# Two-layer transformer with mixers, squared-ReLU MLPs and a product-key expert layer

A Trainium2 kernel in Tile, and a series of changes to it. Each change is traced through the code, then its result is given.

The kernel carries 256 tokens of width 1024 as two tiles of 128 through an attention mixer and MLP, a convolution mixer and MLP, a second mixer, and a product-key expert layer. Weight slabs arrive by DMA, ScalarE rounds them to a high part, VectorE subtracts to get the low part, and `mm3` adds three TensorE products into one PSUM tile. PSUM is split into the tags `acc` and `wk`, four one-bank slots each. Semaphores follow from the tracked reads and writes of tiles, and a tile takes a slot at its first write, once one of its tag's slots is free. In the expert layer `Peer.run` interleaves routing, masks, gate matmuls and expert matmuls over 128 blocks, and `in_order` chains the instructions of four engines in the order in which the code issues them.

## The inputs

The reference program's inputs, by name, type and shape:

~~~text
x: float32 [1, 256, 1024]
c: float32 [1, 1024]
ctx: float32 [1, 256, 1024]
c_ctx: float32 [1024]
ada_w: float32 [2, 1024, 6144]
ada_b: float32 [2, 6144]
attn_w_in: float32 [1, 1024, 2304]
attn_w_out: float32 [1, 1024, 1024]
diff_lambda: float32 [1, 4, 64]
diff_subln_g: float32 [1, 128]
q_norm_g: float32 [1, 64]
k_norm_g: float32 [1, 64]
conv_w_in: float32 [1, 1024, 3072]
conv_w: float32 [1, 3, 1024]
conv_b: float32 [1, 1024]
conv_w_out: float32 [1, 1024, 1024]
mlp_w1: float32 [2, 1024, 4096]
mlp_w2: float32 [2, 4096, 1024]
ln_g: float32 [2, 2, 1024]
ln_b: float32 [2, 2, 1024]
mix_norm_g_2: float32 [1, 1024]
w_in_2: float32 [1, 1024, 6656]
ret_w_branch_2: float32 [1, 1024, 1024]
moba_q_gain_2: float32 [1, 64]
moba_k_gain_2: float32 [1, 64]
moba_w_branch_2: float32 [1, 512, 1024]
rel_bias_2: float32 [32, 8]
w_out_2: float32 [1, 1024, 1024]
ffn_norm_g_2: float32 [1, 1024]
peer_w_q_2: float32 [1, 1024, 2048]
peer_sub_keys_2: float32 [1, 8, 2, 128, 128]
peer_u_2: float32 [1, 16384, 1024]
peer_v_2: float32 [1, 16384, 1024]
~~~

## The kernel

This version passes the check below. Parts that the changes do not touch are left out, as marked.

~~~python
import math
from contextlib import ExitStack, contextmanager, nullcontext
import numpy as np
import concourse.bass as bass
import concourse.tile as tile
from concourse import mybir
F32 = mybir.dt.float32
F32R = mybir.dt.float32r
BF16 = mybir.dt.bfloat16
I32 = mybir.dt.int32
U32 = mybir.dt.uint32
AF = mybir.ActivationFunctionType
OP = mybir.AluOpType
AX = mybir.AxisListType
PSUM = bass.MemoryType.PSUM
DRAM = bass.MemoryType.DRAM
D = 1024
KD = 8
S = 256
NT = 2
HID = 4096
ALPHA = float(4 ** 0.25)
EPS = 1e-6
NEG = -1e30
GRID_W = 64
LAM_INIT = 0.8 - 0.6 * math.exp(0.0)
RECT = ((0, 1, 16), (1, 2, 8), (2, 4, 5), (4, 8, 3), (8, 16, 1))
NCAND = sum((b - a) * w for a, b, w in RECT)
TL = 384
RES = 2
ALAG = 2
LEAD = 2
EARLY = 32
SPARE = 1.6
RATE = 5
SLOW = 3
HOT, LAG = 10, 8
PE = mybir.EngineType.PE
ORDERED = (mybir.EngineType.Activation, mybir.EngineType.DVE, mybir.EngineType.Pool, PE)
ORDER0 = ((0, 1), (0, 2), (0, 3), (1, 0), (1, 1), (1, 2), (1, 3), (0, 4), (0, 5), (0, 6), (0, 7))
def shape_constants():
# ... lines 42 to 73 left out
    sel[:, 0, 0] = sel[:, 1, 1] = 1.0
    return {"k_sel": sel.reshape(128, 2), "k_tabs": np.ascontiguousarray(tabs.astype(f)), "k_dec": dec, "k_causal": causal, "k_oh": oh, "k_ident": ident,
            "k_iota": iota}
class Net:
    def __init__(self, tc, ins, out, dbg):
        self.tc, self.nc, self.i, self.out, self.dbg = tc, tc.nc, ins, out, dbg
        self.bg = []
        self.n, self.pace, self.credit = 0, 1.2, 0.0
        self.normed = None
        self.ahead = {}
        self.mod, self.gate, self.loose = {}, {}, set()
    def name(self, p):
        self.n += 1
        return f"{p}{self.n}"
    def dump(self, key, ap):
        if self.dbg and key in self.dbg:
            self.nc.sync.dma_start(self.dbg[key], ap)
    def tick(self):
        self.credit += self.pace
        while self.credit >= 1.0:
            self.credit -= 1.0
            if self.bg and next(self.bg[0], 0) is None:
                self.bg.pop(0)
    def finish(self, g):
        for _ in g:
            pass
        if g in self.bg:
            self.bg.remove(g)
    def mm3(self, ps, a, b, ak, bk, start, stop):
        nc = self.nc
        nc.tensor.matmul(ps, ak(a[0]), bk(b[0]), start=start, stop=False, skip_group_check=True)
        nc.tensor.matmul(ps, ak(a[0]), bk(b[1]), start=False, stop=False, skip_group_check=True)
        self.last = nc.tensor.matmul(ps, ak(a[1]), bk(b[0]), start=False, stop=stop, skip_group_check=True)
    def slab(self, src, k0, c0, w=512, pool=None, early=False):
        if (src.tensor.name, k0, c0) in self.ahead:
            return self.ahead.pop((src.tensor.name, k0, c0))
        nc = self.nc
        if not early:
            self.tick()
        raw = self.raw.tile([128, 2, 512], F32, name="raw")
        nc.sync.dma_start(raw[:, :, :w], src[k0 * 128:(k0 + 2) * 128, c0:c0 + w].rearrange("(k p) n -> p k n", p=128))
        pool = pool or self.wsp
        hi = pool.tile([128, 2, 512], F32R, name="whi")
        lo = pool.tile([128, 2, 512], F32R, name="wlo")
        after = None if early else self.normed
        with self.tc.issue_after(after.ins) if after else nullcontext():
            self.high = nc.scalar.activation(hi[:, :, :w], raw[:, :, :w], AF.Copy)
        self.low = nc.vector.tensor_tensor(lo[:, :, :w], raw[:, :, :w], hi[:, :, :w].bitcast(F32), op=OP.subtract)
        return hi, lo
    def split(self, full, hi, lo):
        self.rounded = self.nc.scalar.activation(hi, full, AF.Copy)
        return self.nc.vector.tensor_tensor(lo, full, hi.bitcast(F32), op=OP.subtract)
    def acc(self):
        return self.ps.tile([128, 512], F32, name="acc", bufs=4)
    def wk(self):
        return self.ps.tile([128, 512], F32, name="wk", bufs=4)
    def rsqrt(self, x, n):
        nc = self.nc
        p = self.sm
        t = p.tile([128, 16], I32, name="rs_i")
        y = p.tile([128, 16], F32, name="rs_y", bufs=8)
        z = p.tile([128, 16], F32, name="rs_z")
# ... lines 136 to 142 left out
    def rsqrt_of_sum(self, ss):
        nc = self.nc
        v = self.sm.tile([128, 1], F32, name="rv_v")
        nc.vector.tensor_scalar(v, ss, -4.0 / D, -4.0 * EPS, op0=OP.mult, op1=OP.add)
        y = self.sm.tile([128, 1], F32, name="rv_y")
        z = self.sm.tile([128, 1], F32, name="rv_z")
        q = self.sm.tile([128, 1], F32, name="rv_q")
# ... lines 150 to 152 left out
        o = self.sm.tile([128, 1], F32, name="rv_o", bufs=6)
        nc.vector.scalar_tensor_tensor(o, z, 3.0, y, op0=OP.add, op1=OP.mult)
        return o
    def rms(self, src):
        nc = self.nc
        j = self.wd.tile([128, D], BF16, name="junk", bufs=1)
        ss = self.sm.tile([128, 1], F32, name="rms_s")
        nc.scalar.activation(j, src, AF.Square, accum_out=ss)
        return self.rsqrt_of_sum(ss)
    def transpose_in(self, src, t, hT, A=None, B=None, kd=KD):
        nc = self.nc
        sl = slice(t * 128, (t + 1) * 128)
        for g in range(kd // 4):
            ks = slice(g * 4, g * 4 + 4)
            pair = isinstance(hT, tuple)
            full = self.wd.tile([128, 4, 128], F32, name="full", bufs=3) if pair else hT[:, ks, sl]
            p = self.wk()
            for k in range(4):
                nc.tensor.transpose(p[:, k * 128:(k + 1) * 128], src[:, (g * 4 + k) * 128:(g * 4 + k + 1) * 128],
                                    self.ident)
            if A is None:
                nc.vector.tensor_copy(full, p.rearrange("p (k n) -> p k n", k=4))
            else:
                for k in range(4):
                    kk = g * 4 + k
                    pk = p[:, k * 128:(k + 1) * 128]
                    if k % 2:
                        self.shifted = nc.scalar.activation(full[:, k, :], pk, AF.Identity, scale=A[:, kk:kk + 1],
                                                            bias=0.0 if B is None else B[:, kk:kk + 1])
                    elif B is None:
                        ins = nc.vector.tensor_scalar(full[:, k, :], pk, A[:, kk:kk + 1], None, op0=OP.mult)
                    else:
                        nc.vector.tensor_scalar(full[:, k, :], pk, A[:, kk:kk + 1], B[:, kk:kk + 1],
                                                op0=OP.mult, op1=OP.add)
            if pair:
                ins = self.split(full, hT[0][:, ks, sl], hT[1][:, ks, sl])
        return ins
    def hT(self):
        x = self.hp.tile([128, 2, KD, S], F32R, name="hT", bufs=2)
        self.both = x
        return x[:, 0], x[:, 1]
    def x8(self, shape, dt=F32):
        return self.xp.tile(shape, dt, name="x8", bufs=3)
    def bcast(self, src, off, n=D, name="gb", pool=None, bufs=2):
        g = (pool or self.wd).tile([128, n], F32, name=name, bufs=bufs)
        self.nc.gpsimd.dma_start(g, bass.AP(tensor=src.tensor, offset=src.offset + off, ap=[[0, 128], [1, n]]))
        return g
    def lin_T(self, src, c0, n, acts, k=KD, skew=(), last=None, early=()):
        for c in range(0, n, 512):
            w = min(512, n - c)
            slabs = {}
            for p0 in range(0, len(acts), 2):
                pair = acts[p0:p0 + 2]
                ps = [self.acc() for _ in pair]
                for k0 in range(0, k, 2):
                    if k0 not in slabs:
                        slabs[k0] = self.slab(src, k0, c0 + c, w, last if c + 512 >= n else None, c // 512 in early)
                order = [(k0, x) for k0 in range(0, k, 2) for x in range(len(pair))]
                if c // 512 in skew:
                    order.sort(key=lambda o: o[1])
                for k0, x in order:
                    h, t = pair[x]
                    s = slice(t * 128, (t + 1) * 128)
                    for m in range(2):
                        kk = k0 + m
                        self.mm3(ps[x][:, :w], h, slabs[k0], lambda a: a[:, kk, s], lambda b: b[:, m, :w],
                                 kk == 0, kk == k - 1)
                    if k0 + 2 == k:
                        yield (h, t), c // 512, ps[x]
    def lin_by_tile(self, src, h, pool, n=None):
        slabs = {}
        for t in range(NT):
            for c in range(2):
                ps = self.acc()
                for k0 in range(0, KD, 2):
                    if t == 0:
                        slabs[c, k0] = self.slab(src, k0, c * 512, pool=pool if (c if n is None else len(slabs) < n) else None)
                    for kk in (k0, k0 + 1):
                        self.mm3(ps, h, slabs[c, k0], lambda a: a[:, kk, t * 128:(t + 1) * 128],
                                 lambda b: b[:, kk - k0, :], kk == 0, kk == KD - 1)
                yield t, c, ps
    def lin_2(self, both, src, c0):
        ps = [self.wk().rearrange("p (a t) -> p a t", a=2) for _ in range(4)]
        for k0 in range(0, KD, 2):
            hi, lo = self.slab(src, k0, c0)
            for n in range(4):
                c = slice(n * 128, (n + 1) * 128)
                for m in range(2):
                    kk = k0 + m
                    self.nc.tensor.matmul(ps[n], hi[:, m, c], both[:, :, kk, :], start=(kk == 0), stop=False,
                                          skip_group_check=True)
                    self.last = self.nc.tensor.matmul(ps[n][:, 0, :], lo[:, m, c], both[:, 0, kk, :], start=False,
                                                      stop=(kk == KD - 1), skip_group_check=True)
        for n in range(4):
            yield n, ps[n]
    def lin_F(self, hT, src, c0, first=False):
        if first:
            for (h, t), c, ps in self.lin_T(src, c0, 512, [(hT, 0), (hT, 1)], skew=(0,), early=(0,)):
                o = self.wd.tile([128, 512], F32, name="mr", bufs=2)
                self.nc.scalar.activation(o, ps, AF.Copy)
                p = self.wk()
                for n in range(4):
                    self.nc.tensor.transpose(p[:, n * 128:(n + 1) * 128], o[:, n * 128:(n + 1) * 128], self.ident)
                yield slice(0, 4), slice(t * 128, (t + 1) * 128), p.rearrange("p (n t) -> p n t", n=4)
            return
        ps = [self.wk() for _ in range(2)]
        for k0 in range(0, KD, 2):
            sl = self.slab(src, k0, c0)
            for n in range(4):
                for m in range(2):
                    kk = k0 + m
                    self.mm3(ps[n // 2][:, (n % 2) * 256:(n % 2 + 1) * 256], sl, hT,
                             lambda b: b[:, m, n * 128:(n + 1) * 128], lambda a: a[:, kk, :],
                             kk == 0 and n % 2 == 0, kk == KD - 1)
        for n in range(2):
            yield slice(2 * n, 2 * n + 2), slice(0, S), ps[n].rearrange("p (n t) -> p n t", n=2)
    def ada_sums(self, l, g):
        nc = self.nc
        w, ab = self.i["ada_w"][l], self.i["ada_b"]
        self.mod[l, g] = t = self.cp.tile([128, 2, 8], F32, name=f"m{l}{g}")
        raw, stage, acc = {}, [], None
        def product(f, acc):
# ... lines 275 to 283 left out
            b = self.adp.tile([128, 512], F32, name="adab", bufs=1)[:, :256]
# ... lines 285 to 289 left out
            def gate():
                nc.vector.tensor_tensor(b, p[:, :256], b, op=OP.add)
                self.gate[l, g] = gt = self.dr.tile([D], F32, name=f"gate{l}{g}")
# ... lines 293 to 295 left out
        for n in range(2 * KD + 3):
# ... lines 297 to 304 left out
            if n < 2 * KD:
                f, k = divmod(n, KD)
                raw[n] = self.adp.tile([128, 1024], F32, name="adaw", bufs=3)
# ... lines 308 to 322 left out
    def ada_products(self, l, g):
# ... lines 324 to 326 left out
        b = self.adp.tile([128, 512], F32, name="adab", bufs=1)
# ... lines 328 to 334 left out
        for n in range(2 * KD + 1):
            if n < 2 * KD:
                k, f = divmod(n, 2)
                raw[n] = self.adp.tile([128, 1024], F32, name="adaw", bufs=3)
# ... lines 339 to 353 left out
        if g:
            gt = self.dr.tile([D], F32, name=f"gate{l}{g}")
# ... lines 356 to 360 left out
    def ada_fm(self, rows, name):
# ... lines 362 to 365 left out
        t = self.cp.tile([128, 2, 8], F32, name=name)
# ... lines 367 to 369 left out
    def add_norm(self, t, ps, gate):
        nc = self.nc
        r = self.wd.tile([128, D], F32, name="resid", bufs=RES)
        sm = self.sm.tile([128, 2], F32, name="ln_s")
# ... lines 374 to 378 left out
        nm = self.sm.tile([128, 1], F32, name="ln_m")
        nc.vector.scalar_tensor_tensor(nm, sm[:, 0:1], sm[:, 1:2], self.rD, op0=OP.add, op1=OP.mult)
        j = self.wd.tile([128, D], BF16, name="junk", bufs=1)
        ss = self.sm.tile([128, 1], F32, name="ln_q")
# ... lines 383 to 390 left out
    def affine_fm(self, gcol, bcol, sc, sh, name):
        nc = self.nc
        A = self.cp.tile([128, 8], F32, name=name + "A")
        B = self.cp.tile([128, 8], F32, name=name + "B")
# ... lines 395 to 398 left out
    def mlp(self, l, hT, done, vectors, then):
        nc = self.nc
        w1, w2 = self.i["mlp_w1"][l], self.i["mlp_w2"][l]
        acc, hids, both = {}, {}, self.both
        def up(j):
            hid = self.x8([128, 2, 4, S], F32R)
            hids[j] = (hid[:, 0], hid[:, 1])
            if j:
                for n, ps in self.lin_2(both, w1, j * 512):
                    if n % 2 == 0:
                        r = self.wd.tile([128, 512], F32, name="mr", bufs=2).rearrange("p (n t) -> p n t", n=2)
                    nc.scalar.activation(r[:, n % 2, :], ps[:, 1, :], AF.Copy)
                    nc.vector.tensor_tensor(r[:, n % 2, :], ps[:, 0, :], r[:, n % 2, :], op=OP.add)
                    if n % 2:
                        nc.vector.scalar_tensor_tensor(r, r, 0.0, r, op0=OP.max, op1=OP.mult)
                        self.split(r, hids[j][0][:, n - 1:n + 1, :], hids[j][1][:, n - 1:n + 1, :])
                return
            for bs, ts, ps in self.lin_F(hT, w1, 0, first=True):
                r = self.wd.tile([128, 512], F32, name="mr", bufs=2).rearrange("p (n t) -> p n t", n=ps.shape[1])
                nc.scalar.activation(r, ps, AF.Relu)
                nc.vector.tensor_tensor(r, r, r, op=OP.mult)
                self.split(r, hids[j][0][:, bs, ts], hids[j][1][:, bs, ts])
        def down(j, wx):
            if j == 0:
                acc.update({(c, t): self.acc() for t in range(NT) for c in range(2)})
            hid = hids.pop(j)
            slabs = {}
            if j < 7:
                order = [(k0, c, t) for k0 in (0, 2) for c in range(2) for t in range(NT)]
            else:
                order = [(k0, c, t) for t in range(NT) for c in range(2) for k0 in (0, 2)]
            for k0, c, t in order:
                if (k0, c) not in slabs:
                    slabs[k0, c] = self.slab(w2, j * 4 + k0, c * 512, pool=wx)
                s = slice(t * 128, (t + 1) * 128)
                for m in range(2):
                    kk = k0 + m
                    self.mm3(acc[c, t], hid, slabs[k0, c], lambda a: a[:, kk, s], lambda b: b[:, m, :],
                             j == 0 and kk == 0, j == 7 and kk == 3)
                if j == 7 and k0 == 2 and c == 1:
                    done(t, (acc[0, t], acc[1, t]))
        with self.tc.tile_pool(name=f"wx{l}", bufs=4, reuse_waits="tile") as wx:
            up(0)
            for j in range(8):
                if j < 7:
                    up(j + 1)
                if j == 1:
                    vectors()
                if j == 7 and then:
                    src, c0 = then
                    for k0 in range(0, KD, 2):
                        self.ahead[src.tensor.name, k0, c0] = self.slab(src, k0, c0, early=True)
                down(j, wx)
def staggered(n, first, second, lag):
    held = {}
    for k in range(n + lag):
        if k < n:
            held[k] = first(k)
        if k >= lag:
            second(k - lag, held.pop(k - lag))
def rope_apply(net, z, nh, cosT, sinT, dst, halfview, rstd=None):
    nc = net.nc
    n = nh * 64
    t1 = net.wa.tile([128, 512], F32, name="rp1", bufs=1)
    t2 = net.wa.tile([128, 512], F32, name="rp2", bufs=1)
# ... lines 464 to 482 left out
def head_rms(net, z, nh, scale=None):
    nc = net.nc
    n = nh * 64
    j = net.wa.tile([128, 512], F32, name="rp1", bufs=1)
    nc.scalar.activation(j[:, :n], z, AF.Square, scale=1.0 if scale is None else scale)
    ss = net.sm.tile([128, 8], F32, name="hss")
# ... lines 489 to 493 left out
    return r
def trans4(net, src, dst, n=4, vector=False):
    nc = net.nc
    p = net.wk()
    for k in range(n):
        nc.tensor.transpose(p[:, k * 128:(k + 1) * 128], src[:, k * 128:(k + 1) * 128], net.ident)
    p = p[:, :n * 128].rearrange("p (k t) -> p k t", k=n)
    if vector:
        nc.vector.tensor_copy(dst, p)
    else:
        nc.scalar.activation(dst, p, AF.Copy)
def softmax_rows(net, sc, e):
    nc = net.nc
    m = net.sm.tile([128, 1], F32, name="smx")
    nc.vector.tensor_reduce(m, sc, axis=AX.X, op=OP.max, negate=True)
    ss = net.sm.tile([128, 1], F32, name="sms")
    net.exp = nc.scalar.activation(e, sc, AF.Exp, bias=m, accum_out=ss)
    r = net.sm.tile([128, 1], F32, name="smr")
    nc.vector.reciprocal(r, ss)
    return r
def start(net, hL, hC):
    nc, tc, i = net.nc, net.tc, net.i
    w = i["attn_w_in"][0]
    m00 = net.cp.tile([128, 2, KD, 2], F32, name="m00")
    acts = [(hC, 0), (hC, 1), (hL, 0), (hL, 1)]
    ps = [net.acc() for _ in acts]
    with tc.tile_pool(name="start", bufs=1, reuse_waits="tile") as st:
        bias = st.tile([128, 2, KD], F32, name="bias")
        nc.gpsimd.dma_start(bias, i["k_b00"])
        sel = st.tile([128, 2], F32, name="sel")
        nc.gpsimd.dma_start(sel, i["k_sel"])
        zero = st.tile([128, 512], BF16, name="zero")
# ... lines 526 to 533 left out
        def modulation(k):
# ... lines 535 to 537 left out
            a = st.tile([128, KD, 2, 128], F32, name="a00", bufs=3)
# ... lines 539 to 559 left out
            r = st.tile([128, 2, 128], F32, name="r00", bufs=2)
# ... lines 561 to 587 left out
def first_attention(net, hL, hC, kps):
    nc, tc, i = net.nc, net.tc, net.i
    w = i["attn_w_in"][0]
    with tc.tile_pool(name="at", bufs=1, reuse_waits="tile") as ap:
        net.wa = ap
        qA = net.wd.tile([128, 4, S], F32, name="gb", bufs=2)
        kA = net.x8([128, 4, 512])
        qB = net.wd.tile([128, 4, S], F32, name="gb", bufs=2)
        kB = ap.tile([128, 2, 512], F32, name="kB")
        vA = net.x8([128, 4, 512])
        vB = ap.tile([128, 4, 128], F32, name="vB")
# ... lines 599 to 601 left out
        lv = ap.tile([128, 4, 64], F32, name="lv")
        nc.gpsimd.dma_start(lv, bass.AP(tensor=i["diff_lambda"].tensor, offset=i["diff_lambda"].offset,
                                        ap=[[0, 128], [64, 4], [1, 64]]))
        gt = ap.tile([128, NT, 6, 64], F32, name="gt")
# ... lines 606 to 620 left out
        def qk_chunk(acts, dstq):
            for (h, t), ps in acts:
                o = net.wa.tile([128, 512], F32, name="qk_o", bufs=2)
# ... lines 624 to 634 left out
        lj = ap.tile([128, 64], F32, name="lj")
        ls = ap.tile([128, 2], F32, name="ls")
# ... lines 637 to 642 left out
        nlam = ap.tile([128, 1], F32, name="nlam")
# ... lines 644 to 646 left out
        def a_weights(t, only=None):
            s = slice(t * 128, (t + 1) * 128)
            ps = {}
            def scores(h):
                e = net.wd.tile([128, 2, 512], F32, name="resid", bufs=RES)
# ... lines 652 to 658 left out
                nr = net.sm.tile([128, 1], F32, name="nr")
# ... lines 660 to 663 left out
            def turn(h, e):
                net.tick()
                ps[h] = ap.tile([128, 4, 128], F32, name="pT", bufs=4)
                trans4(net, e[:, 0, :], ps[h])
# ... lines 668 to 671 left out
        def a_out(t, ps):
# ... lines 673 to 678 left out
            j = ap.tile([128, 512], F32, name="rp1", bufs=1)
            nc.scalar.activation(j, o_ps, AF.Square)
            ss = net.sm.tile([128, 8], F32, name="hss")
# ... lines 682 to 684 left out
            o = ap.tile([128, 512], F32, name="qk_o", bufs=2)
# ... lines 686 to 690 left out
        def a_turn_out(t, o):
            s = slice(t * 128, (t + 1) * 128)
            f = ap.tile([128, 4, 128], F32, name="pT", bufs=4)
            trans4(net, o, f)
            net.split(f, yT[0][:, 0:4, s], yT[1][:, 0:4, s])
        for (h, t), c, ps in net.lin_T(w, 2048, 256, ctx + lat):
            kt = key_tile(h, t)
            rs = head_rms(net, ps[:, 0:128], 2)
            o = net.wa.tile([128, 128], F32, name="bk_o", bufs=2)
# ... lines 700 to 707 left out
            od = net.wa.tile([128, 2, 2, 64], F32, name="bk_d", bufs=2)
# ... lines 709 to 711 left out
        for (h, t), c, ps in net.lin_T(w, 1536, 512, lat):
            rs = head_rms(net, ps, 8)
            o = net.wa.tile([128, 512], F32, name="qk_o", bufs=2)
# ... lines 715 to 753 left out
        def out1(n, e):
            oa[1] = a_out(1, p1)
# ... lines 756 to 771 left out
def conv_mix(net, hT, vec, yT):
# ... lines 773 to 776 left out
    with tc.tile_pool(name="cv", bufs=1, reuse_waits="tile") as cp:
        for half in range(2):
            gc = cp.tile([128, 4, S], F32, name="gc", bufs=2)
            up = cp.tile([128, 4, S + 2], F32, name="up", bufs=2)
            y = cp.tile([128, 4, S], F32, name="cy", bufs=2)
# ... lines 782 to 797 left out
def second_mixer(net, hT, rs, done, ahead):
# ... lines 799 to 801 left out
    with tc.tile_pool(name="m2", bufs=1, reuse_waits="tile") as mp:
# ... lines 803 to 809 left out
        for a in range(2):
            for (h, t), c, ps in net.lin_T(w, 512 * a, 512, act, skew=(0,) if a == 0 else (), early=(0,) if a == 0 else ()):
                o = mp.tile([128, 512], F32, name="qk_o", bufs=2)
                dr = net.sm.tile([128, 8], F32, name="dr")
# ... lines 814 to 819 left out
        def r_scores(h):
# ... lines 821 to 828 left out
            p = mp.tile([128, 3, 128], F32, name="rp", bufs=3)
# ... lines 830 to 833 left out
        def r_out(h, p):
# ... lines 835 to 844 left out
            for t in range(NT):
                mv = net.sm.tile([128, 4, 2], F32, name="gn_m")
                for k in range(4):
                    st = net.sm.tile([128, 6], F32, name="gn_s")
                    nc.vector.bn_stats(st, o_ps[t][:, k * 128:(k + 1) * 128])
                    nc.vector.bn_aggr(mv[:, k, :], st)
                ve = net.sm.tile([128, 4], F32, name="gn_v")
# ... lines 852 to 859 left out
        mqk = mp.tile([128, 2, 4, S], F32, name="mqk")
        mv_ = mp.tile([128, NT, 512], F32, name="mvv")
        for a, g in ((0, gq), (1, gk)):
            for (h, t), c, ps in net.lin_T(w, 3072 + 512 * a, 512, act):
                hr = head_rms(net, ps, 8, rs[:, t:t + 1])
                o = mp.tile([128, 512], F32, name="qk_o", bufs=2)
# ... lines 866 to 870 left out
        for (h, t), c, ps in net.lin_T(w, 4096, 512, act):
            nc.scalar.activation(mv_[:, t, :], ps, AF.Copy, scale=rs[:, t:t + 1])
        aT = net.hp.tile([128, 2, 2, 4, S], F32R, name="hT", bufs=2)[:, 0]
        aT = (aT[:, 0], aT[:, 1])
        o_m, b_m = [net.acc() for _ in range(NT)], {}
        def m_scores(k):
            g, t = divmod(k, NT)
            n = (t + 1) * 128
            if t == 0:
                b_m[0] = mp.tile([128, 2, 256], F32, name="bias", bufs=2)
                for u in range(2):
                    nc.gpsimd.dma_start(b_m[0][:, u], bass.AP(
                        tensor=net.scr.tensor, offset=net.scr.offset + (2 * g + u) * 128 * TL + 127,
                        ap=[[TL - 1, 128], [1, 256]]))
            sc = [net.wk() for _ in range(2)]
            for u in range(2):
                r = slice(64 * u, 64 * u + 64)
                nc.tensor.matmul(sc[u][:, :n], mqk[r, 0, g, t * 128:(t + 1) * 128], mqk[r, 1, g, :n],
                                 start=True, stop=True)
            e = mp.tile([128, 2, 256], F32, name="sme", bufs=3)[:, :, :n]
            for u in range(2):
                nc.vector.tensor_tensor(e[:, u], sc[u][:, :n], b_m[0][:, u, 256 - n:256], op=OP.add)
                rr = softmax_rows(net, e[:, u], e[:, u])
                nc.vector.tensor_scalar(e[:, u], e[:, u], rr, None, op0=OP.mult)
            return e
        def m_turn(k, e):
            n = 2 * (k % NT + 1)
            pT = mp.tile([128, 4, 128], F32, name="pT", bufs=2)
# ... lines 899 to 913 left out
        def gated(n):
            for _, ((h, t), c, ps) in zip(range(n or 4), rg):
                s = slice(c * 512, (c + 1) * 512)
                g = mp.tile([128, 512], F32, name="qk_o", bufs=2)
# ... lines 918 to 930 left out
        for t in range(NT):
            f = mp.tile([128, 4, 128], F32, name="pT", bufs=2)
# ... lines 933 to 936 left out
        m = [net.wd.tile([128, D], F32, name="gb", bufs=2) for _ in range(NT)]
        sg = [net.wd.tile([128, D], F32, name="resid", bufs=RES) for _ in range(NT)]
# ... lines 939 to 944 left out
        sg = [net.wd.tile([128, D], F32, name="resid", bufs=RES) for _ in range(NT)]
# ... lines 946 to 958 left out
    with tc.tile_pool(name="wo", bufs=3, reuse_waits="tile") as wo:
        for t, c, ps in net.lin_by_tile(i["w_out_2"][0], mT, wo, 3):
            s = slice(c * 512, (c + 1) * 512)
            nc.vector.tensor_tensor(net.X[:, t, s], ps, net.X[:, t, s], op=OP.add)
            if c == 1:
                done(t)
            elif t == 1:
                ahead()
class Keys:
    def __init__(self, net, hT, rs, dst):
        self.net, self.hT, self.rs, self.dst = net, hT, rs, dst
        self.w = net.i["peer_w_q_2"][0]
        self.subT = net.spare.rearrange("p k (a b) -> p (k a) b", a=2)
        net.nc.gpsimd.dma_start(self.subT, net.i["k_subT"])
        self.slabs = {c: self.load(c) for c in (0, 1)}
    def load(self, c):
        net, sl = self.net, []
        for k0 in range(0, KD, 2):
            if c == 1 and k0 < 6:
                sl.append(net.wd.tile([128, D], F32, name="gb" if k0 == 4 else "resid", bufs=2).rearrange(
                    "p (k n) -> p k n", k=2))
            elif c == 1:
                sl.append(net.wsp.tile([128, 2, 512], F32R, name="whi").bitcast(F32))
            else:
                sl.append(net.raw.tile([128, 2, 512], F32, name="raw"))
            net.nc.sync.dma_start(sl[-1], self.w[k0 * 128:(k0 + 2) * 128, c * 512:(c + 1) * 512].rearrange(
                "(k p) n -> p k n", p=128))
        return sl
# ... lines 987 to 1002 left out
    def keys(self, ps, t, m0, n, scale):
        net = self.net
        nc = net.nc
        o, q = (net.wd.tile([128, 512], F32, name="mr", bufs=2)[:, :n * 128] for _ in range(2))
# ... lines 1007 to 1013 left out
def top16(net, sp, src, n, name, v, f, scale):
    nc = net.nc
    ix = sp.tile([128, 16], U32, name=name + "i")
    s2 = sp.tile([128, 128], F32, name="ts", bufs=2)
# ... lines 1018 to 1030 left out
def in_order(tc, engines=ORDERED, loose=()):
# ... lines 1032 to 1035 left out
    for x in traced[n:]:
# ... lines 1037 to 1039 left out
        if e in last:
            tc.add_manual_dep(x, last[e].name, mybir.DependencyInfo(
                mybir.DependencyClass.NoSync, mybir.DependencyReason.DATA), reason="in order")
        last[e] = x
class Peer:
    def __init__(self, net, s, pools):
        self.net, self.s = net, s
        self.sp = sp = pools("route", 2)
        self.ef = [sp.tile([128, 128], F32, name=f"ef{t}", bufs=1) for t in range(NT)]
        self.v = [sp.tile([128, 8, 16], F32, name=f"v{t}", bufs=1) for t in range(NT)]
        self.iota = sp.tile([128, 128], F32, name="iota", bufs=1)
        net.nc.gpsimd.dma_start(self.iota, net.i["k_iota"])
        self.line, self.full, self.wait = [], [], 0
        self.parts = {}
        self.gated = self.active = 0
    def route(self, t, h):
        net, sp, s = self.net, self.sp, self.s
        nc = net.nc
        one = sp.tile([128, 2, 16], F32, name="one")
        two = sp.tile([128, 2, 16], F32, name="two")
        both = sp.tile([128, 2, NCAND], F32, name="both")
        cs, ci = both[:, 0, :], both[:, 1, :]
        yield from top16(net, sp, s[t][:, 2 * h, :], 128, "t1", one[:, 0, :], one[:, 1, :], 128.0)
        yield from top16(net, sp, s[t][:, 2 * h + 1, :], 128, "t2", two[:, 0, :], two[:, 1, :], None)
# ... lines 1064 to 1071 left out
        pos = sp.tile([128, 16], F32, name="pos")
        yield from top16(net, sp, cs, NCAND, "t3", self.v[t][:, h, :], pos, None)
        j = sp.tile([128, 16, NCAND], F32, name="ej", bufs=1)
# ... lines 1075 to 1079 left out
    def softmax(self, t):
        nc, sp, v = self.net.nc, self.sp, self.v[t]
        m = sp.tile([128, 8], F32, name="gm")
        nc.vector.tensor_copy(m, v[:, :, 0])
        nc.vector.tensor_tensor(v, v, m[:, :, None].to_broadcast([128, 8, 16]), op=OP.subtract)
        nc.scalar.activation(v, v, AF.Exp)
        yield
        nc.vector.tensor_reduce(m, v, axis=AX.X, op=OP.add)
        nc.vector.reciprocal(m, m)
        nc.vector.tensor_tensor(v, v, m[:, :, None].to_broadcast([128, 8, 16]), op=OP.mult)
    def turn(self, t):
        net, sp = self.net, self.sp
        nc = net.nc
        x = sp.tile([128, 864], F32, name="ej", bufs=1)[:, :512].rearrange("p (a b) -> p a b", a=4)
        i0, i1 = x[:, 2, :].bitcast(I32), x[:, 3, :].bitcast(I32)
        nc.vector.tensor_copy(i0, self.ef[t])
        nc.vector.tensor_scalar(i1, i0, 7, None, op0=OP.arith_shift_right)
        nc.vector.tensor_copy(x[:, 0, :], i1)
        nc.vector.scalar_tensor_tensor(x[:, 1, :], x[:, 0, :], -128.0, self.ef[t], op0=OP.mult, op1=OP.add)
        yield
        p = net.wk()
        for k in range(2):
            nc.tensor.transpose(p[:, k * 128:(k + 1) * 128], x[:, k, :], net.ident)
        nc.tensor.transpose(p[:, 256:384], self.v[t].rearrange("p a b -> p (a b)"), net.ident)
        nc.scalar.activation(self.col[:, t], p[:, :384].rearrange("p (k t) -> p k t", k=3), AF.Copy)
    def gates(self, t):
        yield from self.softmax(t)
        yield from self.turn(t)
    def masks_of(self, n):
        nc = self.net.nc
        t, m = divmod(n, 128)
        a, b = self.hot[:, n % HOT, :], self.plain[:, n % 16, :]
        col = self.col[:, t]
        if n % 4 == 0:
            nc.vector.tensor_tensor(self.plain[:, n % 16:n % 16 + 4, :],
                                    self.places[:, None, :].to_broadcast([128, 4, 128]),
                                    col[:, 1, m:m + 4, None].to_broadcast([128, 4, 128]), op=OP.is_equal)
        nc.vector.tensor_scalar(a, self.places, col[:, 0, m:m + 1], col[:, 2, m:m + 1], op0=OP.is_equal, op1=OP.mult)
        self.line.append((n, a, b))
    def gates_of(self):
        n, a, b = self.line.pop(0)
        self.done = n + 1
        if n % 4 == 0:
            self.p = self.net.wk()
        k = n % 4
        self.net.nc.tensor.matmul(self.p[:, k * 128:(k + 1) * 128], b, a, start=True, stop=True)
        if k == 3:
            self.full.append((n - 3, self.p))
    def gates_out(self):
        n, p = self.full.pop(0)
        nc, W, m = self.net.nc, self.W, self.active
        p = p.rearrange("p (t e) -> p t e", t=4)
        w = W[:, :, n:n + 4].rearrange("p e t -> p t e")
        if m < 128:
            nc.scalar.activation(w[:, :, m:], p[:, :, m:], AF.Copy)
        if m:
            nc.vector.tensor_tensor(w[:, :, :m], p[:, :, :m], w[:, :, :m], op=OP.mult)
        self.gated = n + 4
    def stream(self, s, aside=False):
        nc, us = self.net.nc, self.us
        raw = us.tile([128, 1024], F32, name="raw", bufs=3)
        nc.sync.dma_start(raw, self.net.i["k_ut"][s] if s < 128 else
                          self.net.i["peer_v_2"][0][(s - 128) * 128:(s - 127) * 128, :])
        hi = us.tile([128, 1024], F32R, name="uhi", bufs=3)
        lo = us.tile([128, 1024], F32R, name="ulo", bufs=3)
        nc.scalar.activation(hi, raw, AF.Copy)
        (nc.gpsimd if aside else nc.vector).tensor_tensor(lo, raw, hi.bitcast(F32), op=OP.subtract)
        self.parts[s] = (hi, lo)
    def first(self, b):
        net = self.net
        if b % 2 == 0:
            self.ps = net.acc()
        u = tuple(x.rearrange("p (k n) -> p k n", k=KD) for x in self.parts.pop(b))
        c = slice((b % 2) * S, (b % 2 + 1) * S)
        for k in range(KD):
            net.mm3(self.ps[:, c], u, self.h2T, lambda x: x[:, k, :], lambda x: x[:, k, :],
                    k == 0 and b % 2 == 0, k == KD - 1)
        if b % 2:
            self.outs.append((b - 1, self.ps))
# ... lines 1159 to 1185 left out
    def run(self, W, h2T, spill):
# ... lines 1187 to 1189 left out
        self.outs, self.late = [], []
        def work():
            for n in ORDER0:
                yield from self.route(*n)
            cols = net.x8([128, 2048])
            self.col = cols[:, 0:768].rearrange("p (t k n) -> p t k n", t=NT, k=3)
            self.hot = cols[:, 768:].rearrange("p (n k) -> p n k", n=HOT)
            g = self.gates(0)
            next(g)
            for n in range(4, 8):
                for k, cost in enumerate(self.route(1, n)):
                    if n == 4 and k in (3, 9):
                        next(g, None)
                    yield cost
            self.plain = net.x8([128, 16, 128])
            self.places = net.acc()[:, :128]
            nc.vector.tensor_copy(self.places, self.iota)
            self.tmp = [net.wk().rearrange("p (e t) -> p e t", e=2) for _ in range(2)]
        bg, credit, todo, late = work(), EARLY, list(range(S)), None
        for b in range(128):
            if b:
                credit += SPARE
            while bg and credit > 0:
                cost = next(bg, None)
                if cost is None:
                    bg, late = None, self.gates(1)
                else:
                    credit -= cost
            if b + LEAD < 256:
                self.stream(b + LEAD, not bg and b + LEAD < 128)
            self.first(b)
            if late:
                if self.wait in (0, 3, 7):
                    while self.full:
                        self.gates_out()
                    next(late, None)
                self.wait += 1
            if not bg and todo is not None:
                for _ in range(RATE if len(todo) < S - 6 * SLOW else SLOW):
                    if todo:
                        self.masks_of(todo.pop(0))
                    if len(self.line) > LAG or not todo:
                        if self.line:
                            self.gates_of()
                            if self.full and self.done % 4 == 2:
                                self.gates_out()
                if not todo:
                    while self.line:
                        self.gates_of()
                        if self.full and (self.done % 4 == 2 or not self.line):
                            self.gates_out()
                    todo = None
            self.times()
            if len(self.outs) > 1 or b == 127:
                while self.outs:
                    self.gelu()
                    if b < 127:
# ... lines 1247 to 1253 left out
        net.X = net.xp.tile([128, NT, D], F32, name="X")
# ... lines 1255 to 1266 left out
def build(tc, ins, out, dbg=None):
# ... lines 1268 to 1270 left out
    with ExitStack() as es:
        def pools(st, reuse="pool"):
            return lambda name, bufs=1, **k: st.enter_context(tc.tile_pool(name=name, bufs=bufs, reuse_waits=reuse, **k))
        P = pools(es)
# ... lines 1275 to 1279 left out
        net.ident = P("ident").tile([128, 128], F32, name="ident")
# ... lines 1281 to 1284 left out
        net.X = net.xp.tile([128, NT, D], F32, name="X")
        net.cT = cp.tile([128, KD, 32], F32, name="cT")
        craw = cp.tile([128, KD, 2], F32, name="craw")
        nc.sync.dma_start(craw, i["k_c"])
        nc.gpsimd.memset(net.cT, 0.0)
        warm = cp.tile([128, 1], F32, name="warm")
        nc.vector.memset(warm, 0.0)
        nc.scalar.activation(warm, warm, AF.Silu)
        nc.scalar.activation(net.cT[:, :, 0:2], craw, AF.Silu)
        net.rD = cp.tile([128, 1], F32, name="rD")
        nc.vector.memset(net.rD, -1.0 / D)
        net.eps = cp.tile([128, 1], F32, name="eps")
        nc.vector.memset(net.eps, 4.0 * EPS)
        vec = cp.tile([128, 208], F32, name="vec")
        net.adab = lambda l, g, f: vec[:, 112 + (6 * l + 2 * g + f) * 8:120 + (6 * l + 2 * g + f) * 8]
        net.ones = cp.tile([128, 32], F32, name="ones")
# ... lines 1301 to 1305 left out
        with ExitStack() as e1:
# ... lines 1307 to 1309 left out
            net.adp = e3.enter_context(tc.tile_pool(name="adaw", bufs=1))
            hL, hC = net.hT(), net.hT()
            kps = start(net, hL, hC)
            net.tabs = cp.tile([128, NT, 4, 64], F32, name="tabs")
            net.decay = cp.tile([128, NT, 2, 8], F32, name="decay")
            net.causal = cp.tile([128, 128], F32, name="causal")
# ... lines 1316 to 1327 left out
            net.finish(g02)
            def after_norm(l, k, AB, then=None):
                box = {}
                def vectors():
                    with tc.issue_after(net.exp.ins):
                        nc.scalar.activation(warm, warm, AF.Sqrt)
                    box["gate"] = net.bcast(net.gate[l, k + 1], 0, name="gate", bufs=1)
                    box["g"] = net.bcast(i["ln_g"], (2 * l + k) * D)
                    box["b"] = net.bcast(i["ln_b"], (2 * l + k) * D)
                def done(t, ps):
                    if t == 0:
                        box["T"] = net.hT()
                    r = net.add_norm(t, ps, box["gate"])
                    box[t] = r
                    last = net.transpose_in(r, t, box["T"], *AB())
                    if t == 1:
                        net.normed = net.rounded
                        with tc.issue_after(last.ins):
                            for tt in range(NT):
                                net.affine_x(tt, box[tt], box["g"], box["b"])
                                net.dump(f"x{2 * l + k + 1}_{tt}", net.X[:, tt, :])
                                if then:
                                    then(tt)
                return box, done, vectors
            def out_proj(src, yT, done, vectors, bufs):
                vectors()
                with tc.tile_pool(name="wo", bufs=bufs, reuse_waits="tile") as wo:
# ... lines 1355 to 1360 left out
            A, B = net.affine_fm(gcol(0, 0), bcol(0, 0), m02[:, 0, :], m01[:, 1, :], "af0")
# ... lines 1362 to 1366 left out
            def AB1():
                if not af1:
                    net.finish(g10)
                    m10 = net.mod[1, 0]
                    af1.append(net.affine_fm(gcol(0, 1), bcol(0, 1), m10[:, 1, :], m10[:, 0, :], "af1"))
                return af1[0]
            hT = box["T"]
            box, done, vectors = after_norm(0, 1, AB1)
            net.mlp(0, hT, done, vectors, (i["conv_w_in"][0], 1024))
            net.scr = net.dr.tile([8, 128, TL], F32, name="scr")
            rb = net.wd.tile([33, 8], F32, name="rb", bufs=1)
            nc.vector.memset(rb, NEG)
            nc.gpsimd.dma_start(rb[0:32, :], i["rel_bias_2"])
            oh = net.wd.tile([128, 512], F32, name="mr", bufs=2)[:33, :TL]
            nc.gpsimd.dma_start(oh, i["k_oh"])
            p = net.wk()
            nc.tensor.matmul(p[0:8, :TL], rb, oh, start=True, stop=True)
            bt = net.wd.tile([128, 512], F32, name="mr", bufs=2)[:8, :TL]
            nc.scalar.activation(bt, p[0:8, :TL], AF.Copy)
            row = net.dr.tile([8, TL], F32, name="row")
# ... lines 1387 to 1394 left out
            A, B = net.affine_fm(gcol(1, 0), bcol(1, 0), m12[:, 0, :], m11[:, 1, :], "af2")
# ... lines 1396 to 1399 left out
            rs = net.sm.tile([128, NT], F32, name="rs_in", bufs=1)
            def scale1(t):
                nc.vector.tensor_copy(rs[:, t:t + 1], net.rms(net.X[:, t, :]))
            A2 = cp.tile([128, 8], F32, name="af3A")
            B2 = cp.tile([128, 8], F32, name="af3B")
# ... lines 1405 to 1407 left out
            hT = box["T"]
            box, done, vectors = after_norm(1, 1, lambda: (A2, B2), scale1)
            net.mlp(1, hT, done, vectors, None)
            rs2 = net.sm.tile([128, NT], F32, name="rs_peer", bufs=1)
            spill = net.dr.tile([S, D], F32, name="spill")
            ones = cp.tile([128, 128], F32, name="ones128")
            nc.vector.memset(ones, 1.0)
            def done2(t):
                net.dump(f"x5_{t}", net.X[:, t, :])
                nc.scalar.dma_start(spill[t * 128:(t + 1) * 128, :], net.X[:, t, :])
                if t == 0:
                    tail["T"], net.spare = (x.bitcast(F32) for x in net.hT())
                last = net.transpose_in(net.X[:, t, :], t, tail["T"], vec[:, 104:112])
                with tc.issue_after(last.ins), tc.issue_after(net.shifted.ins):
                    nc.vector.tensor_copy(rs2[:, t:t + 1], net.rms(net.X[:, t, :]))
                    diag = net.wd.tile([128, 512], F32, name="mr", bufs=2)[:, :128]
                    nc.vector.tensor_scalar(diag, net.ident, rs2[:, t:t + 1], None, op0=OP.mult)
                p = net.wk()[:, :128]
                nc.tensor.matmul(p, ones, diag, start=True, stop=True)
                tail["r", t] = p
            def operand():
                lo = net.xp.tile([128, KD, S], F32R, name="X")
                tail["h2T"] = (net.x8([128, KD, S], F32R), lo)
                for t in range(NT):
                    sl = slice(t * 128, (t + 1) * 128)
                    for g in range(2):
                        ks = slice(g * 4, g * 4 + 4)
                        full = net.wd.tile([128, 4, 128], F32, name="full", bufs=3)
# ... lines 1436 to 1438 left out
            P2 = pools(es, "tile")
            def ahead():
                sc = [net.x8([128, 16, 128]) for _ in range(NT)]
                tail["keys"] = Keys(net, tail["T"], rs2, sc)
# ... lines 1443 to 1460 left out
        W = P2("weights", 1).tile([128, 128, S], F32, name="W")
        with in_order(tc):
            pr.run(W, tail["h2T"], spill)
_INS = ['x', 'ada_w', 'ada_b', 'attn_w_in', 'attn_w_out', 'diff_lambda', 'diff_subln_g', 'q_norm_g', 'k_norm_g',
# ... lines 1465 to 1480 left out
def kernel(**inputs):
# ... lines 1482 to 1485 left out
    for n, a in arrays(inputs).items():
        ins[f"in_{n}"] = a
        aps[n] = nc.dram_tensor(f"in_{n}", a.shape, mybir.dt.from_np(a.dtype), kind="ExternalInput").ap()
    out = nc.dram_tensor("out_0_dram", (1, S, D), F32, kind="ExternalOutput").ap()
# ... lines 1490 to 1494 left out
~~~

## The check

Each version is built for the chip and then run in the instruction-level simulator with its race detector on. The run must end, and the outputs must be finite and agree with the reference within bounds. A version can fail by a data race (a PSUM bank conflict among them), a semaphore race, a deadlock, NaN or inf, wrong values, a read of memory that it has not written, or a refusal by the build. The simulator fills memory that was never written with NaN and refuses most reads of bytes that still belong to an earlier tile. Tile gives a tile its slot at its first write; tiles of one tag take their slots in the order in which the code first writes them, while other ready work may be reordered; a deadlock over slots is found when the kernel is built.

## Change 1, to the kernel above

~~~diff
--- before.py
+++ after.py
@@ -188,9 +188,7 @@
                 ins = self.split(full, hT[0][:, ks, sl], hT[1][:, ks, sl])
         return ins
     def hT(self):
-        x = self.hp.tile([128, 2, KD, S], F32R, name="hT", bufs=2)
-        self.both = x
-        return x[:, 0], x[:, 1]
+        return tuple(self.hp.tile([128, KD, S], F32R, name="hT", bufs=4) for _ in range(2))
     def x8(self, shape, dt=F32):
         return self.xp.tile(shape, dt, name="x8", bufs=3)
     def bcast(self, src, off, n=D, name="gb", pool=None, bufs=2):
@@ -231,20 +229,6 @@
                         self.mm3(ps, h, slabs[c, k0], lambda a: a[:, kk, t * 128:(t + 1) * 128],
                                  lambda b: b[:, kk - k0, :], kk == 0, kk == KD - 1)
                 yield t, c, ps
-    def lin_2(self, both, src, c0):
-        ps = [self.wk().rearrange("p (a t) -> p a t", a=2) for _ in range(4)]
-        for k0 in range(0, KD, 2):
-            hi, lo = self.slab(src, k0, c0)
-            for n in range(4):
-                c = slice(n * 128, (n + 1) * 128)
-                for m in range(2):
-                    kk = k0 + m
-                    self.nc.tensor.matmul(ps[n], hi[:, m, c], both[:, :, kk, :], start=(kk == 0), stop=False,
-                                          skip_group_check=True)
-                    self.last = self.nc.tensor.matmul(ps[n][:, 0, :], lo[:, m, c], both[:, 0, kk, :], start=False,
-                                                      stop=(kk == KD - 1), skip_group_check=True)
-        for n in range(4):
-            yield n, ps[n]
     def lin_F(self, hT, src, c0, first=False):
         if first:
             for (h, t), c, ps in self.lin_T(src, c0, 512, [(hT, 0), (hT, 1)], skew=(0,), early=(0,)):
@@ -399,21 +383,11 @@
     def mlp(self, l, hT, done, vectors, then):
         nc = self.nc
         w1, w2 = self.i["mlp_w1"][l], self.i["mlp_w2"][l]
-        acc, hids, both = {}, {}, self.both
+        acc, hids = {}, {}
         def up(j):
             hid = self.x8([128, 2, 4, S], F32R)
             hids[j] = (hid[:, 0], hid[:, 1])
-            if j:
-                for n, ps in self.lin_2(both, w1, j * 512):
-                    if n % 2 == 0:
-                        r = self.wd.tile([128, 512], F32, name="mr", bufs=2).rearrange("p (n t) -> p n t", n=2)
-                    nc.scalar.activation(r[:, n % 2, :], ps[:, 1, :], AF.Copy)
-                    nc.vector.tensor_tensor(r[:, n % 2, :], ps[:, 0, :], r[:, n % 2, :], op=OP.add)
-                    if n % 2:
-                        nc.vector.scalar_tensor_tensor(r, r, 0.0, r, op0=OP.max, op1=OP.mult)
-                        self.split(r, hids[j][0][:, n - 1:n + 1, :], hids[j][1][:, n - 1:n + 1, :])
-                return
-            for bs, ts, ps in self.lin_F(hT, w1, 0, first=True):
+            for bs, ts, ps in self.lin_F(hT, w1, j * 512, first=(j == 0)):
                 r = self.wd.tile([128, 512], F32, name="mr", bufs=2).rearrange("p (n t) -> p n t", n=ps.shape[1])
                 nc.scalar.activation(r, ps, AF.Relu)
                 nc.vector.tensor_tensor(r, r, r, op=OP.mult)
@@ -870,7 +844,7 @@
                 trans4(net, o, mqk[:, a, :, t * 128:(t + 1) * 128])
         for (h, t), c, ps in net.lin_T(w, 4096, 512, act):
             nc.scalar.activation(mv_[:, t, :], ps, AF.Copy, scale=rs[:, t:t + 1])
-        aT = net.hp.tile([128, 2, 2, 4, S], F32R, name="hT", bufs=2)[:, 0]
+        aT = net.hp.tile([128, 2, 4, S], F32R, name="hT", bufs=4)
         aT = (aT[:, 0], aT[:, 1])
         o_m, b_m = [net.acc() for _ in range(NT)], {}
         def m_scores(k):
@@ -968,7 +942,7 @@
     def __init__(self, net, hT, rs, dst):
         self.net, self.hT, self.rs, self.dst = net, hT, rs, dst
         self.w = net.i["peer_w_q_2"][0]
-        self.subT = net.spare.rearrange("p k (a b) -> p (k a) b", a=2)
+        self.subT = net.hp.tile([128, 16, 128], F32, name="hT", bufs=4)
         net.nc.gpsimd.dma_start(self.subT, net.i["k_subT"])
         self.slabs = {c: self.load(c) for c in (0, 1)}
     def load(self, c):
@@ -1205,27 +1179,27 @@
             self.places = net.acc()[:, :128]
             nc.vector.tensor_copy(self.places, self.iota)
             self.tmp = [net.wk().rearrange("p (e t) -> p e t", e=2) for _ in range(2)]
-        bg, credit, todo, late = work(), EARLY, list(range(S)), None
+            for t in range(NT):
+                self.softmax(t)
+                yield 1.5
+            for t in range(NT):
+                self.turn(t)
+                yield 1.0
+        bg, credit, todo = work(), EARLY, list(range(S))
         for b in range(128):
             if b:
                 credit += SPARE
             while bg and credit > 0:
                 cost = next(bg, None)
                 if cost is None:
-                    bg, late = None, self.gates(1)
+                    bg = None
                 else:
                     credit -= cost
             if b + LEAD < 256:
                 self.stream(b + LEAD, not bg and b + LEAD < 128)
             self.first(b)
-            if late:
-                if self.wait in (0, 3, 7):
-                    while self.full:
-                        self.gates_out()
-                    next(late, None)
-                self.wait += 1
             if not bg and todo is not None:
-                for _ in range(RATE if len(todo) < S - 6 * SLOW else SLOW):
+                for _ in range(RATE):
                     if todo:
                         self.masks_of(todo.pop(0))
                     if len(self.line) > LAG or not todo:
@@ -1416,7 +1390,7 @@
                 net.dump(f"x5_{t}", net.X[:, t, :])
                 nc.scalar.dma_start(spill[t * 128:(t + 1) * 128, :], net.X[:, t, :])
                 if t == 0:
-                    tail["T"], net.spare = (x.bitcast(F32) for x in net.hT())
+                    tail["T"] = net.hp.tile([128, KD, S], F32, name="hT", bufs=4)
                 last = net.transpose_in(net.X[:, t, :], t, tail["T"], vec[:, 104:112])
                 with tc.issue_after(last.ins), tc.issue_after(net.shifted.ins):
                     nc.vector.tensor_copy(rs2[:, t:t + 1], net.rms(net.X[:, t, :]))
~~~

The change gives each half of `hT` its own tile in a four-slot tag, sends every `up(j)` through `lin_F` instead of `lin_2`, and replaces the `late` steps with `softmax` and `turn` calls inside `work`. Two things are to be checked: whether every `hT` slot is released before its next tile is first written, and whether `self.col[:, 1]` is written before `masks_of` reads it.

`hT` now makes two tiles of `[128, KD, S]`, 8 KiB per partition each, in four slots. `aT`, `subT` and `tail["T"]` take one such tile each, none needed longer than the 16 KiB tile it replaces. In `mlp`, `up(7)` makes the last reads of the old pair and is traced before `down(7)`, whose `done` first writes the new pair. Two and two fit four slots, so the first place holds.

`self.col[:, 1]` is columns 384 to 767 of the `cols` tile. In `work`, `next(g)` and two later steps run `gates(0)`, which writes `self.col[:, 0]` alone. For token tile 1 the code now has the bare calls `self.softmax(t)` and `self.turn(t)`. Both bodies contain `yield`, so each call only builds a generator that nothing advances; `yield 1.5` hands over a cost. `self.gates(1)` is gone.

`masks_of(128)` has `t` = 1 and reads `col[:, 1, m:m + 4, None]`, columns 512 to 515. Nothing wrote them for this tile, and its `x8` slot still carries an earlier tile's bytes there.

Verdict: it reads memory that it has not written, or goes out of bounds.

Result: the version read memory that it had not written, or went out of bounds.

~~~text
RuntimeError: Attempt to read data for sbuf tensor x8_11396 (id: 1847) accessed memory that's potentially conflicting with
  - x8_9194 (line 193, 
~~~

## Change 2, to the kernel above

~~~diff
--- before.py
+++ after.py
@@ -1220,8 +1220,6 @@
             self.first(b)
             if late:
                 if self.wait in (0, 3, 7):
-                    while self.full:
-                        self.gates_out()
                     next(late, None)
                 self.wait += 1
             if not bg and todo is not None:
~~~

The change removes the loop in `run` that emptied `self.full` through `gates_out` before each step of `late`. Two things are to be checked: whether `turn` can get its `net.wk()` slot without waiting on a `gates_out` issued after it, and whether `self.col[:, 1]` is written before `masks_of` reads it for tokens from 128 up.

`wk` has four slots. `self.tmp` keeps two from its first writes in `gelu` onward, and each `gates_of` group holds one until its `gates_out`. `gates(1)` is stepped at `self.wait` 0, 3 and 7, and the third step reaches `p = net.wk()`. Seven blocks at `SLOW` = 3 precede it: 21 masks, and with `LAG` = 8, 13 calls of `gates_of`. Groups 0–3 and 4–7 left at `self.done` 6 and 10. Group 8–11 sits in `self.full`, due at 14, and step 12 has opened another tile. Four slots are held, and `turn` asks for a fifth.

The transposes in `turn` wait for group 8–11's slot. That group's `gates_out` copy is a ScalarE instruction traced later, which `in_order` chains behind `turn`'s own `nc.scalar.activation(self.col[:, t], ...)`. That activation needs the transposes. Step 12's group cannot finish either: steps 13 to 15 follow the transposes on TensorE. The circle is closed.

`self.col[:, 1]` would be written with 235 tokens left in `todo`, ahead of `masks_of(128)`; that order is right, but the schedule cannot reach it.

Verdict: it deadlocks.

Result: the version deadlocked.

~~~text
DeadlockException: Deadlock detected!
Tile wk_12203 (needed by I-12204, InstMatmult from kernel.py::1102) is waiting for a slot of tag 'wk' (without tag= or offset=, a tile's tag is its name) of pool 'psum' (bufs=4); all of that tag's slots are held by wk_11890, wk_11891, wk_12125, wk_12168.
Tile raw_12365 (needed by I-12366, InstDMACopy from kernel.py::1141) is waiting for a slot of tag 'raw' (without tag= or offset=, a tile's tag is its name) of pool 'stream' (bufs=3); all of that tag's slots are held by raw_12225, raw_12271, raw_12317.
If the tiles on a line above must be live at the same time, raise bufs= for their tag or give some of them another tag.
  line 1488, in kernel: with tile.TileContext(nc) as tc:
~~~

## Change 3, to the kernel above

~~~diff
--- before.py
+++ after.py
@@ -188,9 +188,7 @@
                 ins = self.split(full, hT[0][:, ks, sl], hT[1][:, ks, sl])
         return ins
     def hT(self):
-        x = self.hp.tile([128, 2, KD, S], F32R, name="hT", bufs=2)
-        self.both = x
-        return x[:, 0], x[:, 1]
+        return tuple(self.hp.tile([128, KD, S], F32R, name="hT", bufs=4) for _ in range(2))
     def x8(self, shape, dt=F32):
         return self.xp.tile(shape, dt, name="x8", bufs=3)
     def bcast(self, src, off, n=D, name="gb", pool=None, bufs=2):
@@ -231,20 +229,6 @@
                         self.mm3(ps, h, slabs[c, k0], lambda a: a[:, kk, t * 128:(t + 1) * 128],
                                  lambda b: b[:, kk - k0, :], kk == 0, kk == KD - 1)
                 yield t, c, ps
-    def lin_2(self, both, src, c0):
-        ps = [self.wk().rearrange("p (a t) -> p a t", a=2) for _ in range(4)]
-        for k0 in range(0, KD, 2):
-            hi, lo = self.slab(src, k0, c0)
-            for n in range(4):
-                c = slice(n * 128, (n + 1) * 128)
-                for m in range(2):
-                    kk = k0 + m
-                    self.nc.tensor.matmul(ps[n], hi[:, m, c], both[:, :, kk, :], start=(kk == 0), stop=False,
-                                          skip_group_check=True)
-                    self.last = self.nc.tensor.matmul(ps[n][:, 0, :], lo[:, m, c], both[:, 0, kk, :], start=False,
-                                                      stop=(kk == KD - 1), skip_group_check=True)
-        for n in range(4):
-            yield n, ps[n]
     def lin_F(self, hT, src, c0, first=False):
         if first:
             for (h, t), c, ps in self.lin_T(src, c0, 512, [(hT, 0), (hT, 1)], skew=(0,), early=(0,)):
@@ -399,21 +383,11 @@
     def mlp(self, l, hT, done, vectors, then):
         nc = self.nc
         w1, w2 = self.i["mlp_w1"][l], self.i["mlp_w2"][l]
-        acc, hids, both = {}, {}, self.both
+        acc, hids = {}, {}
         def up(j):
             hid = self.x8([128, 2, 4, S], F32R)
             hids[j] = (hid[:, 0], hid[:, 1])
-            if j:
-                for n, ps in self.lin_2(both, w1, j * 512):
-                    if n % 2 == 0:
-                        r = self.wd.tile([128, 512], F32, name="mr", bufs=2).rearrange("p (n t) -> p n t", n=2)
-                    nc.scalar.activation(r[:, n % 2, :], ps[:, 1, :], AF.Copy)
-                    nc.vector.tensor_tensor(r[:, n % 2, :], ps[:, 0, :], r[:, n % 2, :], op=OP.add)
-                    if n % 2:
-                        nc.vector.scalar_tensor_tensor(r, r, 0.0, r, op0=OP.max, op1=OP.mult)
-                        self.split(r, hids[j][0][:, n - 1:n + 1, :], hids[j][1][:, n - 1:n + 1, :])
-                return
-            for bs, ts, ps in self.lin_F(hT, w1, 0, first=True):
+            for bs, ts, ps in self.lin_F(hT, w1, j * 512, first=(j == 0)):
                 r = self.wd.tile([128, 512], F32, name="mr", bufs=2).rearrange("p (n t) -> p n t", n=ps.shape[1])
                 nc.scalar.activation(r, ps, AF.Relu)
                 nc.vector.tensor_tensor(r, r, r, op=OP.mult)
@@ -870,7 +844,7 @@
                 trans4(net, o, mqk[:, a, :, t * 128:(t + 1) * 128])
         for (h, t), c, ps in net.lin_T(w, 4096, 512, act):
             nc.scalar.activation(mv_[:, t, :], ps, AF.Copy, scale=rs[:, t:t + 1])
-        aT = net.hp.tile([128, 2, 2, 4, S], F32R, name="hT", bufs=2)[:, 0]
+        aT = net.hp.tile([128, 2, 4, S], F32R, name="hT", bufs=4)
         aT = (aT[:, 0], aT[:, 1])
         o_m, b_m = [net.acc() for _ in range(NT)], {}
         def m_scores(k):
@@ -968,7 +942,7 @@
     def __init__(self, net, hT, rs, dst):
         self.net, self.hT, self.rs, self.dst = net, hT, rs, dst
         self.w = net.i["peer_w_q_2"][0]
-        self.subT = net.spare.rearrange("p k (a b) -> p (k a) b", a=2)
+        self.subT = net.hp.tile([128, 16, 128], F32, name="hT", bufs=4)
         net.nc.gpsimd.dma_start(self.subT, net.i["k_subT"])
         self.slabs = {c: self.load(c) for c in (0, 1)}
     def load(self, c):
@@ -1416,7 +1390,7 @@
                 net.dump(f"x5_{t}", net.X[:, t, :])
                 nc.scalar.dma_start(spill[t * 128:(t + 1) * 128, :], net.X[:, t, :])
                 if t == 0:
-                    tail["T"], net.spare = (x.bitcast(F32) for x in net.hT())
+                    tail["T"] = net.hp.tile([128, KD, S], F32, name="hT", bufs=4)
                 last = net.transpose_in(net.X[:, t, :], t, tail["T"], vec[:, 104:112])
                 with tc.issue_after(last.ins), tc.issue_after(net.shifted.ins):
                     nc.vector.tensor_copy(rs2[:, t:t + 1], net.rms(net.X[:, t, :]))
~~~

The change splits the paired `hT` tile into separate tiles of a four-slot tag, gives `aT` and `subT` tiles of their own there, and replaces `lin_2` with `lin_F` in `up(j)` for `j` > 0. Two things are to be checked: whether the two groups sharing each `lin_F` bank accumulate correctly under one `start`, and whether each `hT` slot is released before its next tile's first write.

`lin_F` takes two `wk` banks. In each, even `n` owns columns 0–255 and odd `n` 256–511, with `start` set by `kk == 0 and n % 2 == 0`: one `start` among 48 matmuls, on the first. The Trainium skill's PSUM page says that such a matmul clears the written-bits of the whole bank, and that a later one overwrites where the bit is clear and adds where it is set. Odd `n` therefore overwrites with its first matmul, at `kk` = 0, and adds afterwards. Same-bank dependencies keep the traced order. `mm3` forms the high-high, high-low and low-high products, and Relu followed by squaring gives `max(r,0)*r`. The sums are right.

Every tile of the tag is 8 KiB: `KD`·256·4, 2·4·256·4 for `aT`, 16·128·4 for `subT`. In `mlp` the old pair's last readers, in `up(7)`, are traced before `down(7)` calls `done`, which writes the new pair: 2 + 2 slots. At the end `tail["T"]` is first written in `done2(0)` and `subT` in `ahead()`; beside them `lin_by_tile` still reads the pair `mT`, 1 + 1 + 2. Elsewhere each 16 KiB tile of the earlier version became at most two 8 KiB tiles that are needed no longer than it was, so no first write needs a release traced after it.

Verdict: it passes the check.

Result: the version passed the check.

## Change 4, on top of change 3

~~~diff
--- before.py
+++ after.py
@@ -1205,12 +1205,12 @@
                     if len(self.line) > LAG or not todo:
                         if self.line:
                             self.gates_of()
-                            if self.full and self.done % 4 == 2:
-                                self.gates_out()
+                    if self.full:
+                        self.gates_out()
                 if not todo:
                     while self.line:
                         self.gates_of()
-                        if self.full and (self.done % 4 == 2 or not self.line):
+                        if self.full:
                             self.gates_out()
                     todo = None
             self.times()
@@ -1264,6 +1264,7 @@
         warm = cp.tile([128, 1], F32, name="warm")
         nc.vector.memset(warm, 0.0)
         nc.scalar.activation(warm, warm, AF.Silu)
+        nc.gpsimd.dma_start(net.ident, i["k_ident"])
         nc.scalar.activation(net.cT[:, :, 0:2], craw, AF.Silu)
         net.rD = cp.tile([128, 1], F32, name="rD")
         nc.vector.memset(net.rD, -1.0 / D)
~~~

The change calls `gates_out` whenever `self.full` holds a group, instead of at fixed values of `self.done`, and adds a DMA of `k_ident` into `net.ident` during `build`. Two things are to be checked: whether `net.ident` holds the identity, ordered against that DMA, at every transpose, and whether each `gates_out` reads `self.p` only after all four matmuls of its group.

`net.ident` is one `[128, 128]` tile. The added `nc.gpsimd.dma_start(net.ident, i["k_ident"])` writes all of it and is traced before `start(net, hL, hC)`. The transposes in `transpose_in`, `lin_F`, `trans4` and `turn` are issued by code that runs later. Each is a tracked read of that tile and waits on the semaphore of the DMA that last wrote it, whose full count, by the Trainium skill's DMA page, means that the data has landed. Any other write of the tile is ordered against this one by the same tracking. The identity is in place at every transpose.

`gates_of` issues one matmul per step and appends `(n - 3, self.p)` only at `k == 3`. A non-empty `self.full` thus means four traced matmuls, and `gates_out` reads the tile in the entry, which makes ScalarE and VectorE wait for TensorE.

Groups now leave at `self.done` 4, 8 and 12. When `turn(1)` takes its `wk` tile, 13 gate steps have been traced, so one group is open: two slots in `self.tmp`, one for the group, one for `turn`, four in all. The closing `while` copies at 252 and 256, leaving none behind.

Verdict: it passes the check.

Result: the version passed the check.

## Change 5, on top of change 3

~~~diff
--- before.py
+++ after.py
@@ -33,7 +33,6 @@
 EARLY = 32
 SPARE = 1.6
 RATE = 5
-SLOW = 3
 HOT, LAG = 10, 8
 PE = mybir.EngineType.PE
 ORDERED = (mybir.EngineType.Activation, mybir.EngineType.DVE, mybir.EngineType.Pool, PE)
@@ -80,7 +79,6 @@
         self.bg = []
         self.n, self.pace, self.credit = 0, 1.2, 0.0
         self.normed = None
-        self.ahead = {}
         self.mod, self.gate, self.loose = {}, {}, set()
     def name(self, p):
         self.n += 1
@@ -105,8 +103,6 @@
         nc.tensor.matmul(ps, ak(a[0]), bk(b[1]), start=False, stop=False, skip_group_check=True)
         self.last = nc.tensor.matmul(ps, ak(a[1]), bk(b[0]), start=False, stop=stop, skip_group_check=True)
     def slab(self, src, k0, c0, w=512, pool=None, early=False):
-        if (src.tensor.name, k0, c0) in self.ahead:
-            return self.ahead.pop((src.tensor.name, k0, c0))
         nc = self.nc
         if not early:
             self.tick()
@@ -380,7 +376,7 @@
         nc.vector.scalar_tensor_tensor(B, sc, 1.0, bcol, op0=OP.add, op1=OP.mult)
         nc.vector.tensor_tensor(B, B, sh, op=OP.add)
         return A, B
-    def mlp(self, l, hT, done, vectors, then):
+    def mlp(self, l, hT, done, vectors):
         nc = self.nc
         w1, w2 = self.i["mlp_w1"][l], self.i["mlp_w2"][l]
         acc, hids = {}, {}
@@ -418,10 +414,6 @@
                     up(j + 1)
                 if j == 1:
                     vectors()
-                if j == 7 and then:
-                    src, c0 = then
-                    for k0 in range(0, KD, 2):
-                        self.ahead[src.tensor.name, k0, c0] = self.slab(src, k0, c0, early=True)
                 down(j, wx)
 def staggered(n, first, second, lag):
     held = {}
@@ -1023,7 +1015,7 @@
         self.v = [sp.tile([128, 8, 16], F32, name=f"v{t}", bufs=1) for t in range(NT)]
         self.iota = sp.tile([128, 128], F32, name="iota", bufs=1)
         net.nc.gpsimd.dma_start(self.iota, net.i["k_iota"])
-        self.line, self.full, self.wait = [], [], 0
+        self.line, self.full = [], []
         self.parts = {}
         self.gated = self.active = 0
     def route(self, t, h):
@@ -1179,27 +1171,27 @@
             self.places = net.acc()[:, :128]
             nc.vector.tensor_copy(self.places, self.iota)
             self.tmp = [net.wk().rearrange("p (e t) -> p e t", e=2) for _ in range(2)]
-        bg, credit, todo, late = work(), EARLY, list(range(S)), None
+            for t in range(NT):
+                self.softmax(t)
+                yield 1.5
+            for t in range(NT):
+                self.turn(t)
+                yield 1.0
+        bg, credit, todo = work(), EARLY, list(range(S))
         for b in range(128):
             if b:
                 credit += SPARE
             while bg and credit > 0:
                 cost = next(bg, None)
                 if cost is None:
-                    bg, late = None, self.gates(1)
+                    bg = None
                 else:
                     credit -= cost
             if b + LEAD < 256:
                 self.stream(b + LEAD, not bg and b + LEAD < 128)
             self.first(b)
-            if late:
-                if self.wait in (0, 3, 7):
-                    while self.full:
-                        self.gates_out()
-                    next(late, None)
-                self.wait += 1
             if not bg and todo is not None:
-                for _ in range(RATE if len(todo) < S - 6 * SLOW else SLOW):
+                for _ in range(RATE):
                     if todo:
                         self.masks_of(todo.pop(0))
                     if len(self.line) > LAG or not todo:
@@ -1346,7 +1338,7 @@
                 return af1[0]
             hT = box["T"]
             box, done, vectors = after_norm(0, 1, AB1)
-            net.mlp(0, hT, done, vectors, (i["conv_w_in"][0], 1024))
+            net.mlp(0, hT, done, vectors)
             net.scr = net.dr.tile([8, 128, TL], F32, name="scr")
             rb = net.wd.tile([33, 8], F32, name="rb", bufs=1)
             nc.vector.memset(rb, NEG)
@@ -1381,7 +1373,7 @@
                 nc.vector.tensor_tensor(B2, bcol(1, 1), vec[:, 96:104], op=OP.mult)
             hT = box["T"]
             box, done, vectors = after_norm(1, 1, lambda: (A2, B2), scale1)
-            net.mlp(1, hT, done, vectors, None)
+            net.mlp(1, hT, done, vectors)
             rs2 = net.sm.tile([128, NT], F32, name="rs_peer", bufs=1)
             spill = net.dr.tile([S, D], F32, name="spill")
             ones = cp.tile([128, 128], F32, name="ones128")
~~~

The change drops the `ahead` slab prefetch and the `SLOW` rate, and replaces the `late` steps in `run` with `softmax` and `turn` calls at the end of `work`. Two things are to be checked: whether both token tiles of `self.col` are written before `masks_of` reads them, and whether the `conv_w_in` slabs, loaded at their point of use, can follow `net.normed` without a cycle.

`self.col` covers columns 0 to 767 of `cols`, 384 per token tile. `work` advances `gates(0)` three times, and its last step writes `self.col[:, 0]`. For tile 1 there remain only the statements `self.softmax(t)` and `self.turn(t)`. Each function holds a `yield`, so the call returns a generator and executes no line of the body; nothing iterates it, and `self.gates(1)` has been removed. The activation into `self.col[:, 1]` is never issued. `masks_of` reaches `n` = 128, where `divmod` gives `t` = 1, and VectorE reads columns 512 to 515. They were not written for this tile: its `x8` slot, one of three, holds an older tile's bytes there. The read is refused.

At the second place, `slab` without `early` puts `self.high` behind `self.normed`, which `done(1)` sets to `net.rounded` inside `down(7)`. That rounding depends on `down(7)`'s matmuls, whose slabs were all traced before the assignment. The `conv_w_in` slabs are traced after `mlp` returns, so any such edge of theirs points back to earlier work and closes no cycle. The unwritten half of `self.col` decides.

Verdict: it reads memory that it has not written, or goes out of bounds.

Result: the version read memory that it had not written, or went out of bounds.

~~~text
RuntimeError: Attempt to read data for sbuf tensor x8_11396 (id: 1847) accessed memory that's potentially conflicting with
  - x8_9194 (line 189, 
~~~
